# A change to a kernel

A Trainium2 kernel in Tile for eight cores. Each change is traced through the code before it is run; then its result is given, and at the end why.

## The inputs

From the reference program:

~~~python
D_MODEL = 1024
BATCH = 1
SEQ = 512
DEPTH = 2
DEC_BATCH = 1
DEC_SEQ = 1024
PAST_LEN = 128
HEAD_DIM = 64
GRID_W = 64
A_HEADS = 8
A_KV_HEADS = 2
A_ROPE_THETA = 10000.0
A_Q_BLOCK = 128
B_HEADS = 8
B_PATTERNS = ((128, 1), (512, 4), (2048, 16))
B_ROPE_THETA = 500000.0
B_ROPE_DIMS = HEAD_DIM // 4
B_Q_BLOCK = 64
C_HEADS = 12
C_WIN_H = 8
C_WIN_W = 16
D_GROUPS = 4
D_GROUP_DIM = 64
A_WIDTH = A_HEADS * HEAD_DIM
A_KV_WIDTH = A_KV_HEADS * HEAD_DIM
B_WIDTH = B_HEADS * HEAD_DIM
C_WIDTH = C_HEADS * HEAD_DIM
D_WIDTH = D_GROUPS * D_GROUP_DIM
AB_SPLITS = (A_WIDTH, A_KV_WIDTH, A_KV_WIDTH, A_WIDTH, B_WIDTH, B_WIDTH, B_WIDTH, B_WIDTH)
AB_IN = sum(AB_SPLITS)
AB_OUT = A_WIDTH + B_WIDTH
CD_SPLITS = (C_WIDTH, C_WIDTH, C_WIDTH, C_WIDTH, D_WIDTH, D_WIDTH)
CD_IN = sum(CD_SPLITS)
CD_OUT = C_WIDTH + D_WIDTH
N_EVEN = (DEPTH + 1) // 2
N_ODD = DEPTH // 2
EPS = 1e-6
NEG_INF = -1e30
kernel_name = 'hybrid_bidir_encoder_two_groups'
_drawn_inputs = setup_float32
def setup_float32(seed: int = 0) -> dict:
    key = jax.random.key(0)
    ks = jax.random.split(key, 16)
    f32 = jnp.float32
    d = D_MODEL
    return {
        'x_prompt': jax.random.normal(ks[0], (BATCH, SEQ, d), f32),
        'x_sample': jax.random.normal(ks[1], (DEC_BATCH, DEC_SEQ, d), f32),
        'c_prompt': jax.random.normal(ks[2], (BATCH, d), f32),
        'c_sample': jax.random.normal(ks[3], (DEC_BATCH, d), f32),
        'pre_g': 1.0 + 0.1 * jax.random.normal(ks[4], (DEPTH, d), f32),
        'post_g': 1.0 + 0.1 * jax.random.normal(ks[5], (DEPTH, d), f32),
        'ada_w': 0.3 * d ** -0.5 * jax.random.normal(ks[6], (DEPTH, d, 3 * d), f32),
        'ada_b': 0.01 * jax.random.normal(ks[7], (DEPTH, 3 * d), f32),
        'w_in_ab': d ** -0.5 * jax.random.normal(ks[8], (N_EVEN, d, AB_IN), f32),
        'w_out_ab': AB_OUT ** -0.5 * jax.random.normal(ks[9], (N_EVEN, AB_OUT, d), f32),
        'qn_a': 1.0 + 0.1 * jax.random.normal(ks[10], (N_EVEN, HEAD_DIM), f32),
        'kn_a': 1.0 + 0.1 * jax.random.normal(ks[11], (N_EVEN, HEAD_DIM), f32),
        'w_in_cd': d ** -0.5 * jax.random.normal(ks[12], (N_ODD, d, CD_IN), f32),
        'w_out_cd': CD_OUT ** -0.5 * jax.random.normal(ks[13], (N_ODD, CD_OUT, d), f32),
        'rpb_c': 0.1 * jax.random.normal(ks[14], (N_ODD, C_HEADS, 2 * C_WIN_H - 1, 2 * C_WIN_W - 1), f32),
        'lin_d': D_WIDTH ** -0.5 * jax.random.normal(ks[15], (N_ODD, D_WIDTH, D_WIDTH), f32),
    }
def setup_float32(seed=0):
    import zlib
    import numpy as np
    out = dict(_drawn_inputs(seed))
    spreads = {}
    factors = {'ada_b': 3.288, 'qn_a': 8.0, 'kn_a': 8.0, 'rpb_c': 8.0}
    for name, (base, spread) in spreads.items():
        noise = np.random.default_rng([zlib.crc32(name.encode()), seed]).standard_normal(out[name].shape)
        drawn = base * np.exp(spread * noise) if base else spread * noise
        out[name] = __import__('jax').numpy.asarray(drawn.astype(out[name].dtype))
    for name, factor in factors.items():
        out[name] = (out[name] * factor).astype(out[name].dtype)
    return out
def setup_inputs():
    return {k: jnp.asarray(v).astype(jnp.bfloat16) for k, v in setup_float32(0).items()}
~~~

## The kernel

This version passes the check below. Parts that the changes do not touch are left out, as marked.

~~~python
import math
import numpy as np
import ml_dtypes
from concourse import mybir
import concourse.bass as bass
BF = mybir.dt.bfloat16
F32 = mybir.dt.float32
AF = mybir.ActivationFunctionType
AX = mybir.AxisListType
OP = mybir.AluOpType
NEG = -1e30
EPS = 1e-6
G8 = [list(range(8))]
def input_shard_spec():
    return {
        "ada_w": (None, None, ("core_a", "core_b", "hbm")),
        "ada_b": (None, ("core_a", "core_b", "hbm")),
    }
def _bf(a):
    return np.ascontiguousarray(np.asarray(a, np.float64)).astype(np.float32).astype(ml_dtypes.bfloat16)
def _ln2_pair():
    best = None
    for ka in range(128):
        a = 1.0 + ka / 128.0
        b = float(_bf([math.log(2.0) / a])[0])
        e = abs(a * b - math.log(2.0))
        if best is None or e < best[0]:
            best = (e, a, b)
    return best[1], best[2]
def _consts():
    I = np.eye(128)
    J = I[::-1]
# ... lines 33 to 42 left out
    RA = np.zeros((64, 64))
# ... lines 44 to 46 left out
    RB = np.zeros((64, 64))
    for d in range(16):
        RB[(d + 8) % 16, d] = 1
    Z = np.zeros((64, 64))
# ... lines 51 to 60 left out
    def m23(R, ch):
        tq = 512 * ch + 4 * np.arange(128)
        tk = 4 * np.arange(16 * R)
        d = np.abs(tq[:, None] - tk[None, :])
        cnt = (d <= 256).astype(int) + (d % 16 == 0)
        return np.choose(cnt, [NEG, 0.0, lb])
# ... lines 67 to 84 left out
    def order(R):
        if R == 16:
            return [(i // 8, i % 8) for i in range(128)]
        return [((i % 64) // 8, 8 * (i // 64) + i % 8) for i in range(128)]
    def cmask(R):
# ... lines 90 to 94 left out
        def blk(qb, kb, edge):
            ccols = []
            for qr, qc in od:
                r0 = min(max(qr - 4, 0), R - 8)
                rv = (krev >= r0) & (krev < r0 + 8)
                Q = qb * cb + qc
                K = kb * cb + kcev
                c0 = min(max(Q - 8, 0), 48) if edge else Q - 8
                cv = (K >= c0) & (K < c0 + 16)
                ccols.append(np.where(rv & cv, 0.0, NEG))
            return np.stack(ccols, 0)[::-1, ::-1]
        nb = 64 // cb
# ... lines 107 to 112 left out
        def loc(hi):
            o = []
            for q in range(nl):
                row = std
                if hi == 0 and q == 0:
                    row = [ng] + e0
                if hi == 1 and q == nl - 1:
                    row = e1 + [ng]
                o.append(row)
            if nl == 4:
                o = [o[0], o[1], o[3]]
            return [b for row in o for b in row]
# ... lines 125 to 130 left out
_C = _consts()
_FIRST = ["I", "ONE"]
_SMALL = ["O64", "R1", "NI", "IA", "BM", "M23S", "M23P", "J", "C64", "S64"]
_ROPE = ["COS1", "SIN1"]
def _dft():
    tS = np.array([w * 64 + r * 8 + c for r in range(8) for w in range(16) for c in range(8)])
    tP = np.array([w * 64 + r * 8 + c for r in range(8) for w in range(8) for c in range(8)])
    aS = 2 * np.pi * ((tS[:, None] * tS[None, :]) % 1024) / 1024
    aP = 2 * np.pi * ((tP[:, None] * tP[None, :]) % 512) / 512
    S = np.stack([np.cos(aS), -np.sin(aS)]) / 32.0
    P = np.stack([np.cos(aP), -np.sin(aP)]) / math.sqrt(512.0)
    return _bf(S), _bf(P)
def kernel(tc, ins, outs):
    nc = tc.nc
    V, A_, P_, T_, S_ = nc.vector, nc.scalar, nc.gpsimd, nc.tensor, nc.sync
# ... lines 146 to 151 left out
    sb = es.enter_context(tc.tile_pool(name="sb", bufs=1))
    wk = es.enter_context(tc.tile_pool(name="wk", bufs=2))
    pp = es.enter_context(tc.tile_pool(name="pp", bufs=2, space=bass.MemoryType.PSUM))
    A_.preload_act_table_set("natural_log_exp_and_others")
    def after(ins_, dep):
        tc.add_manual_dep(ins_.ins, dep.ins.name, mybir.DependencyInfo(mybir.DependencyClass.Sync, mybir.DependencyReason.DATA),
                          reason="load order")
        return ins_
    def behind(ins_, dep):
        tc.add_manual_dep(ins_.ins, dep.ins.name, mybir.DependencyInfo(mybir.DependencyClass.NoSync, mybir.DependencyReason.DATA),
                          reason="issue order")
        return ins_
    ahead, lastmm, strict = [None], [None], [False]
    paced = []
    def pace(ins_):
        if len(paced) >= 2:
            after(ins_, paced[-2])
        paced.append(ins_)
        return ins_
    def ps_s():
        return pp.tile([128, 1024], F32, tag="s", name="ps_s")
    def ps_o():
        return pp.tile([128, 512], F32, tag="o", name="ps_o")
    def ps_p(dt=F32, n=512):
        return pp.tile([128, n], dt, tag="p", name="ps_p")
    def mm(out, l, r, st=True, sp=True, skip=False):
        prev = lastmm[0]
        lastmm[0] = T_.matmul(out, lhsT=l, rhs=r, start=st, stop=sp, skip_group_check=skip)
        if strict[0]:
            behind(lastmm[0], prev)
        elif ahead[0] is not None:
            behind(lastmm[0], ahead[0])
        return lastmm[0]
    TK = (64, 128)
    NS = (512, 1024)
    XP = sb.tile([64, 1024], BF, tag="XP", name="XP")
    S_.dma_start(out=XP[:], in_=ins["x_prompt"][0].rearrange("(r c) d -> r c d", c=64)[:, bass.ds(pid * 8, 8), :])
    K = {}
    def load_consts(eng, names, nm):
        ws = [_C[k].shape[1] for k in names]
        d = nc.inline_tensor(_bf(np.concatenate([_C[k] for k in names], 1)), name="cst_" + nm)
        t = sb.tile([128, sum(ws)], BF, name="cst" + nm)
        i = eng.dma_start(out=t[:], in_=d[:, :])
        K["all_" + nm] = t
        o = 0
        for k, w in zip(names, ws):
            K[k] = t[:, o:o + w]
            o += w
        return i
    vc = sb.tile([16, 128], BF, name="vc")
    A_.dma_start(out=vc[0:8, :], in_=ins["c_prompt"][0].rearrange("(k p) -> k p", p=128))
    A_.dma_start(out=vc[8:16, :], in_=ins["c_sample"][0].rearrange("(k p) -> k p", p=128))
    load_consts(A_, _FIRST, "first")
    vr = sb.tile([38, 128], BF, name="vr")
    A_.dma_start(out=vr[32:38, :], in_=ins["ada_b"].rearrange("l (k p) -> (l k) p", p=128))
    A_.dma_start(out=vr[0:16, :], in_=ins["pre_g"].rearrange("l (k p) -> (l k) p", p=128))
    A_.dma_start(out=vr[16:32, :], in_=ins["post_g"].rearrange("l (k p) -> (l k) p", p=128))
    adwt = sb.tile([128, 2, 8, 384], BF, tag="DS", name="adwt")
    adw = [adwt[:, 0], adwt[:, 1]]
    S_.dma_start(out=adw[0], in_=ins["ada_w"][0].rearrange("(k p) c -> p k c", p=128))
    gq = sb.tile([128, 1], F32, name="gq")
    gk = sb.tile([128, 1], F32, name="gk")
    gqb = sb.tile([128, 1], BF, name="gqb")
    gkb = sb.tile([128, 1], BF, name="gkb")
    V.memset(gqb[:], 1.0)
    V.memset(gkb[:], 1.0)
    A_.dma_start(out=gqb[0:64, :], in_=ins["qn_a"][0].rearrange("(p o) -> p o", o=1))
    A_.dma_start(out=gkb[0:64, :], in_=ins["kn_a"][0].rearrange("(p o) -> p o", o=1))
    V.tensor_scalar(gq[:], gqb[:], 0.125, None, op0=OP.mult)
    V.tensor_copy(gk[:], gkb[:])
    epst = sb.tile([128, 1], F32, name="epst")
    V.memset(epst[:], EPS)
    epsq = sb.tile([128, 1], F32, name="epsq")
    V.memset(epsq[0:64], EPS)
    V.memset(epsq[64:128], 1.0)
    W0 = sb.tile([128, 8, 512], BF, tag="W", name="W0")
    wab = ins["w_in_ab"][0].rearrange("(k p) c -> p k c", p=128)
    offs = [(0, pid), (1280, pid), (512, hi), (1792, pid), (768, pid), (2816, pid), (640, hi), (2304, pid)]
    def load_w0(i):
        o, m = offs[i]
        return S_.dma_start(out=W0[:, :, i * 64:i * 64 + 64], in_=wab[:, :, bass.ds(m * 64 + o, 64)])
    load_w0(0)
    load_w0(1)
    XS = sb.tile([128, 1024], BF, tag="XS", name="XS")
    S_.dma_start(out=XS[:], in_=ins["x_sample"][0].rearrange("(r c) d -> r c d", c=64)[:, bass.ds(pid * 8, 8), :])
    X = (XP, XS)
    evP = sb.tile([128, 8, 512], BF, tag="evP", name="evP")
    evS = sb.tile([128, 2, 8, 512], BF, tag="evS", name="evS")
    def ag(dst, src, stream):
        with tc.collective(replica_groups=G8, shared_outs=[dst], sems=1, stream=stream) as cc:
            inc = cc.remote_dma_broadcast_einops(dst, src, remote_sem=cc.sems[0], repeat="R p f -> S p R f")
            cc.wait_inc(cc.sems[0], inc, acquire=[dst])
    def gather(s, xn):
        if s == 0:
            ag(evP[:], xn[:].rearrange("p k t -> p (k t)"), "P")
        else:
            for kh in range(2):
                ag(evS[:, kh], xn[:, 4 * kh:4 * kh + 4].rearrange("p k t -> p (k t)"), f"S{kh}")
    def hsrc(s, k, r=None):
        if s == 0:
            v = evP[:, :, k * 64:(k + 1) * 64]
        else:
            v = evS[:, k // 4, :, (k % 4) * 128:(k % 4 + 1) * 128]
        return v if r is None else v[:, r]
    pv = ps_p(BF, 1024)
    T_.transpose(pv[:, 0:16], vc[:], K["I"][0:16, 0:16])
    cx = sb.tile([128, 16], F32, name="cx")
    V.tensor_scalar(cx[:], pv[:, 0:16], -40.0, None, op0=OP.max)
    cs = sb.tile([128, 16], F32, name="cs")
    A_.activation(cs[:], cx[:], AF.Exp, scale=-1.0)
    V.tensor_scalar(cs[:], cs[:], 1.0, None, op0=OP.add)
    V.reciprocal(cs[:], cs[:])
    csl = sb.tile([128, 2, 8], BF, name="csl")
    V.tensor_tensor(csl[:].rearrange("p a b -> p (a b)"), cs[:], cx[:], op=OP.mult)
    pv = ps_p(BF, 1024)
    T_.transpose(pv[:, 0:38], vr[:], K["I"][0:38, 0:38])
    vec = sb.tile([128, 38], F32, name="vec")
    V.tensor_copy(vec[:], pv[:, 0:38])
    mods = []
    def mod_l(l):
        ps = ps_p()
        for b in range(3):
            for k in range(8):
                mm(ps[:, b * 2:b * 2 + 2], adw[l][:, k, b * 128:(b + 1) * 128], csl[:, :, k], k == 0, k == 7)
        mine = sb.tile([128, 3, 2], F32, name=f"mm{l}")
        V.tensor_tensor(mine[:], ps[:, 0:6].rearrange("p (b c) -> p b c", c=2),
                        vec[:, 32 + 3 * l:35 + 3 * l].unsqueeze(2).broadcast_to([128, 3, 2]), op=OP.add)
        allm = sb.tile([128, 8, 6], F32, name=f"ma{l}")
        ag(allm[:], mine[:].rearrange("p b c -> p (b c)"), "M")
        mv = allm[:].rearrange("p r (b c) -> p (r b) c", c=2)
        sh = mv[:, 0:8, :]
        Aw = sb.tile([128, 8, 2], F32, name=f"Aw{l}")
        V.tensor_scalar(Aw[:], mv[:, 8:16, :], 1.0, None, op0=OP.add)
        V.tensor_tensor(Aw[:], Aw[:], vec[:, 8 * l:8 + 8 * l].unsqueeze(2).broadcast_to([128, 8, 2]), op=OP.mult)
        Gw = sb.tile([128, 8, 2], F32, name=f"Gw{l}")
        V.tensor_tensor(Gw[:], mv[:, 16:24, :], vec[:, 16 + 8 * l:24 + 8 * l].unsqueeze(2).broadcast_to([128, 8, 2]), op=OP.mult)
        mods.append((sh, Aw, Gw))
    def rms_col(src, tk, nm):
        junk = wk.tile([128, 1024], BF, tag="sq", name="junk", bufs=1)
        ss = sb.tile([128, 1], F32, name=nm)
        A_.activation(junk[0:tk], src, AF.Square, accum_out=ss[0:tk])
        A_.activation(ss[0:tk], ss[0:tk], AF.Ln, bias=epst[0:tk], scale=1.0 / 1024)
        A_.activation(ss[0:tk], ss[0:tk], AF.Exp, scale=-0.5)
        return ss[0:tk]
    def flip(src, tk):
        pt = ps_p(BF, 1024)
        for k in range(8):
            t = T_.transpose(pt[:, k * tk:(k + 1) * tk], src[0:tk, k * 128:(k + 1) * 128], K["I"][0:tk, 0:tk])
            if ahead[0] is not None:
                behind(t, ahead[0])
        return pt
    def x_norm(s):
        tk = TK[s]
        ss = rms_col(X[s][:], tk, f"ss{s}")
        xh = wk.tile([128, 1024], BF, tag="pT", name="xh", bufs=3)
        V.tensor_scalar(xh[0:tk], X[s][:], ss, None, op0=OP.mult)
        return flip(xh, tk)
    def x_copy(s, pt):
        xn = wk.tile([128, 8, TK[s]], BF, tag=f"xn{s}", name="xn", bufs=1)
        cp = V.tensor_copy(xn[:], pt[:, 0:8 * TK[s]].rearrange("p (k t) -> p k t", k=8))
        return xn, cp
# ... lines 313 to 319 left out
    rope = sb.tile([128, 2, 1024], BF, tag="rope", name="rope")
    after(S_.dma_start(out=rope[:], in_=rope_d[:, :].rearrange("p (a b) -> p a b", a=2)), cpP)
    for i in (6, 7, 4, 5):
        after(load_w0(i), cpP)
    warm = ps_s()
    fc = K["ONE"]
    for i in range(24):
        w = mm(warm[:, 0:256], fc, K["all_first"][:, 0:256])
        if i == 0:
            after(w, cpP)
    ptS = x_norm(1)
    def aug(nm, n, v):
        t = sb.tile([65, n], BF, name=nm)
        P_.memset(t[64:65, :], v)
        return t
    qA = [aug(f"qA{s}", NS[s], 0.0) for s in range(2)]
    qB = [aug(f"qB{s}", NS[s], 0.0) for s in range(2)]
    kA = [aug(f"kA{s}", NS[s], 1.0) for s in range(2)]
    kB = [aug(f"kB{s}", NS[s], 1.0) for s in range(2)]
    VAB = [sb.tile([128, NS[s] // 128, 192], BF, tag=f"VAB{s}", name=f"VAB{s}") for s in range(2)]
    VN = [sb.tile([128, NS[s] // 128, 128], BF, tag=f"VN{s}", name=f"VN{s}") for s in range(2)]
    for s in range(2):
        P_.memset(VAB[s][:, :, 64:128], 1.0)
        P_.memset(VN[s][:, :, 0:64], 1.0)
    gt = [sb.tile([128, NS[s]], BF, tag=f"gt{s}", name=f"gt{s}") for s in range(2)]
    def proj(rhs, W, col, m=128, n=512, po=ps_p):
        ps = po()
        for k in range(8):
            mm(ps[0:m, 0:n], W[:, k, col:col + m], rhs(k), k == 0, k == 7)
        return ps
    def gate_evac(ps, dst, m=128, n=512):
        gv = wk.tile([128, 512], BF, tag="gv", name="gv")
        V.tensor_scalar(gv[0:m, 0:n], ps, -40.0, None, op0=OP.max)
        ex = wk.tile([128, 512], F32, tag="t2", name="ex")
        A_.activation(ex[0:m, 0:n], gv[0:m, 0:n], AF.Exp, scale=-1.0)
        A_.activation(ex[0:m, 0:n], ex[0:m, 0:n], AF.Ln, bias=1.0)
        sg = wk.tile([128, 512], BF, tag="eg", name="sg")
        A_.activation(sg[0:m, 0:n], ex[0:m, 0:n], AF.Exp, scale=-1.0)
        P_.tensor_tensor(dst, gv[0:m, 0:n], sg[0:m, 0:n], op=OP.mult)
    hnP = sb.tile([128, 8, 512], BF, tag="WUU", name="hnP")
    hnS = sb.tile([128, 8, 1024], BF, tag="Wo1", name="hnS")
    def l0_h(s):
        sh, Aw, _ = mods[0]
        hn = hnP if s == 0 else hnS
        for k in range(8):
            o = hn[:, k, :].rearrange("p (w r c) -> p w r c", r=8, c=8)
            i = hsrc(s, k).rearrange("p r (w c) -> p w r c", c=8)
            if s == 1 and k in (2, 5):
                A_.activation(o, i, AF.Identity, bias=sh[:, k, s:s + 1], scale=Aw[:, k, s:s + 1])
            else:
                r = V.tensor_scalar(o, i, Aw[:, k, s:s + 1], sh[:, k, s:s + 1], op0=OP.mult, op1=OP.add)
        return r
    def weave(*gens):
        gens = [[w, g] for w, g in gens]
        while gens:
            for e in list(gens):
                for _ in range(e[0]):
                    try:
                        next(e[1])
                    except StopIteration:
                        gens.remove(e)
                        break
    def run(g):
        for _ in g:
            pass
    def l0_qk(c):
        s = 0 if c == 0 else 1
        h = max(c - 1, 0)
        hn = hnP if s == 0 else hnS[:, :, 512 * h:512 * h + 512]
        sl = slice(512 * h, 512 * h + 512)
        rhs = lambda k: hn[:, k, :]
        aux = []
        for i, (col, g) in enumerate(((0, gq), (128, gk))):
            ps = proj(rhs, W0, col)
            sq = wk.tile([128, 512], BF, tag="eg", name="sqq")
            A_.activation(sq[:], ps[:], AF.Square)
            qs = wk.tile([128, 512], BF, tag="qs", name="qs")
            V.tensor_scalar(qs[:], ps[:], g[:], None, op0=OP.mult)
            t1 = wk.tile([128, 512], F32, tag="t1", name="t1")
            P_.tensor_tensor(t1[:], qs[:], rope[:, 0, sl], op=OP.mult)
            aux.append((sq, qs, t1))
            yield
        for i, (sq, qs, t1) in enumerate(aux):
            da, db = (qA, qB) if i == 0 else (kA, kB)
            mr = ps_s()
            mq, pr = mr[:, 0:512], mr[:, 512:1024]
            mm(mq, K["O64"], sq[:])
            mm(pr, K["R1"], qs[:])
            rinv = wk.tile([128, 512], F32, tag="rq", name="rq", bufs=1)
            A_.activation(rinv[:], mq, AF.Ln, bias=epsq[:])
            A_.activation(rinv[:], rinv[:], AF.Exp, scale=-0.5)
            t2 = wk.tile([128, 512], F32, tag="t2", name="t2")
            V.tensor_tensor(t2[:], pr, rope[:, 1, sl], op=OP.mult)
            V.tensor_tensor(t1[:], t1[:], t2[:], op=OP.add)
            V.tensor_tensor(da[s][0:64, sl], t1[0:64], rinv[0:64], op=OP.mult)
            A_.copy(db[s][0:64, sl], t1[64:128])
            yield
    def l0_vg(c):
        s = 0 if c == 0 else 1
        h = max(c - 1, 0)
        hn = hnP if s == 0 else hnS[:, :, 512 * h:512 * h + 512]
        sl = slice(512 * h, 512 * h + 512)
        rhs = lambda k: hn[:, k, :]
        for q0 in range(0, 4, 2):
            pv_ = ps_p()
            for q in range(2):
                for k in range(8):
                    mm(pv_[:, q * 128:(q + 1) * 128], hn[:, k, q0 + q:512:4], W0[:, k, 384:512], k == 0, k == 7)
            for j in range(2):
                for k in range(8):
                    mm(pv_[:, 256 + j * 64:256 + (j + 1) * 64], hn[:, k, (q0 + j) * 128:(q0 + j + 1) * 128], W0[:, k, 448:512], k == 0, k == 7)
            dst = VAB[s][:, 4 * h + q0:4 * h + q0 + 2, :].rearrange("p t (a d) -> p t a d", d=64)
            V.tensor_copy(dst[:, :, 0::2, :], pv_[:, 0:256].rearrange("p (q a d) -> p q a d", q=2, a=2))
            A_.copy(VN[s][:, 4 * h + q0:4 * h + q0 + 2, 64:128], pv_[:, 256:384].rearrange("p (q d) -> p q d", q=2))
            yield
        gate_evac(proj(rhs, W0, 256)[:], gt[s][:, sl])
        yield
    def rows_to(dst, mt, n0, n):
        for i in range(n):
            mm(dst[64:65, i * 128:(i + 1) * 128], mt[:, n0 + i:n0 + i + 1], K["NI"])
    def attnA_max(s):
        n = NS[s]
        nt = n // 128
        m = wk.tile([128, 8], BF, tag="mA", name="mA")
        for i in range(nt):
            ps = ps_s()
            for j in range(n // 512):
                mm(ps[:, j * 512:(j + 1) * 512], qA[s][:, i * 128:(i + 1) * 128], kA[s][:, j * 512:(j + 1) * 512])
            V.reduce_max(m[:, i:i + 1], ps[:, 0:n], axis=AX.X)
            yield
        for b in range(n // 512):
            pr = ps_p()
            rows_to(pr, m, 4 * b, 4)
            A_.copy(qA[s][64:65, b * 512:(b + 1) * 512], pr[64:65, :])
        yield
    def attnA(s):
        n = NS[s]
        nt = n // 128
        os_ = [ps_o() for _ in range(n // 512)]
        for t in range(nt):
            c, q = t // 4, t % 4
            ps = ps_s()
            for j in range(n // 512):
                mm(ps[:, j * 512:(j + 1) * 512], kA[s][:, 512 * c + q:512 * c + 512:4], qA[s][:, j * 512:(j + 1) * 512])
            pT = wk.tile([128, 1024], BF, tag="pT", name="pT", bufs=3)
# ... lines 465 to 470 left out
    r1row = sb.tile([65, 1024], BF, tag="r1row", name="r1row")
    def attnB_parts(s):
        n = NS[s]
        R = n // 64
        nt = n // 128
        nh = n // 512
        m1 = wk.tile([128, 8], BF, tag="mB1", name="mB1")
        m2 = wk.tile([128, 8], BF, tag="mB2", name="mB2")
        q_, k_ = qB[s], kB[s]
        W = 16 * R
        def win(j):
            w = min(max(2 * j - 1, 0), R - 4)
            return w * 64, (w - (2 * j - 1)) * 64 + 64
        def cls(t, q, g=None):
            return t[:, q:n:4] if g is None else t[:, 512 * g + q:512 * g + 512:4]
        mk = (lambda c: K["M23S"][:, c * 256:(c + 1) * 256]) if s == 1 else (lambda c: K["M23P"])
        for g in range(nh):
            ps = ps_s()
            for jj in range(4):
                j = 4 * g + jj
                w, bo = win(j)
                o = ps[:, jj * 256:(jj + 1) * 256]
                mm(o, q_[:, 128 * j:128 * j + 128], k_[:, w:w + 256], True, False)
                mm(o, K["I"], K["BM"][:, bo:bo + 256], False, True)
            V.reduce_max(m1[:, 4 * g:4 * g + 4], ps[:].rearrange("p (a b) -> p a b", a=4), axis=AX.X)
            yield
            ps = ps_s()
            for q in range(4):
                o = ps[:, q * W:(q + 1) * W]
                mm(o, cls(q_, q, g), cls(k_, q), True, False)
                mm(o, K["IA"], mk(g), False, True)
            V.reduce_max(m2[:, 4 * g:4 * g + 4], ps[:, 0:4 * W].rearrange("p (a b) -> p a b", a=4), axis=AX.X)
            yield
        for g in range(nh):
            pr = ps_p()
            rows_to(pr, m1, 4 * g, 4)
            A_.copy(r1row[64:65, g * 512:(g + 1) * 512], pr[64:65, :])
            pr = ps_p()
            rows_to(pr, m2, 4 * g, 4)
            qv = q_[64:65, g * 512:(g + 1) * 512].rearrange("p (i q) -> p q i", q=4)
            V.tensor_tensor(qv, pr[64:65, :].rearrange("p (q i) -> p q i", q=4),
                            r1row[64:65, g * 512:(g + 1) * 512].rearrange("p (i q) -> p q i", q=4), op=OP.min)
        yield "max"
        os_ = [ps_o() for _ in range(nh)]
        first = [True] * nh
        for g in range(nh):
            ps = ps_s()
            for q in range(4):
                o = ps[:, q * W:(q + 1) * W]
                mm(o, cls(k_, q, g), cls(q_, q), True, False)
                mm(o, K["IA"], mk(g), False, True)
            pT = wk.tile([128, 1024], BF, tag="pT", name="pT", bufs=3)
            A_.activation(pT[:, 0:4 * W], ps[:, 0:4 * W], AF.Exp)
            for q in range(4):
                for b in range(nh):
                    mm(os_[b][:, q:512:4], VAB[s][:, 4 * g + q, 64:192], pT[:, q * W + b * 128:q * W + b * 128 + 128],
                       first[b], False, True)
                    first[b] = False
            yield
        for g in range(nh):
            ps = ps_s()
            for jj in range(4):
                j = 4 * g + jj
                w, bo = win(j)
                o = ps[:, jj * 256:(jj + 1) * 256]
                mm(o, k_[:, 128 * j:128 * j + 128], q_[:, w:w + 256], True, False)
                mm(o, K["I"], K["BM"][:, bo:bo + 256], False, True)
            pT = wk.tile([128, 1024], BF, tag="pT", name="pT", bufs=3)
            A_.activation(pT[:], ps[:], AF.Exp)
            for jj in range(4):
                j = 4 * g + jj
                w, _ = win(j)
                for b in range(nh):
# ... lines 544 to 547 left out
                    mm(os_[b][:, x0 - 512 * b:x1_ - 512 * b], VN[s][:, j, :],
                       pT[:, jj * 256 + x0 - w:jj * 256 + x1_ - w], False, last, True)
            yield
        stash(s, os_, 64)
        yield
    def upto_max(g):
        for v in g:
            if v == "max":
                return
            yield
    stg = [(sb.tile([128, NS[s]], BF, tag=f"rd{s}", name=f"rd{s}"), sb.tile([128, NS[s]], BF, tag=f"ot{s}", name=f"ot{s}")) for s in range(2)]
    def stash(s, os_, lo):
        rd, ot = stg[s]
        for b, o in enumerate(os_):
            sl = slice(b * 512, (b + 1) * 512)
            ld = wk.tile([128, 512], F32, tag="t1", name="ld")
            A_.activation(ld[lo:lo + 64], o[64 - lo:128 - lo, :], AF.Ln)
            V.tensor_tensor(ot[lo:lo + 64, sl], o[lo:lo + 64, :], gt[s][lo:lo + 64, sl], op=OP.mult)
            A_.activation(rd[lo:lo + 64, sl], ld[lo:lo + 64], AF.Exp, scale=-1.0)
    def mix0(s):
        rd, ot = stg[s]
        mt = sb.tile([128, 8, TK[s]], BF, tag=f"mx{s}", name=f"mx{s}")
        for b in range(NS[s] // 512):
            sl = slice(b * 512, (b + 1) * 512)
            V.tensor_tensor(mt[:, :, b * 64:(b + 1) * 64].rearrange("p r (w c) -> p w r c", c=8),
                            ot[:, sl].rearrange("p (w r c) -> p w r c", r=8, w=8),
                            rd[:, sl].rearrange("p (w r c) -> p w r c", r=8, w=8), op=OP.mult)
        return mt
    def a2a(pairs, stream):
        with tc.collective(replica_groups=G8, shared_outs=[d for d, _ in pairs], sems=len(pairs), stream=stream) as cc:
            incs = [cc.remote_dma_broadcast_einops(d, s_, remote_sem=cc.sems[i], rearrange="R P S F -> S P R F")
                    for i, (d, s_) in enumerate(pairs)]
            for i, (d, _) in enumerate(pairs):
                cc.wait_inc(cc.sems[i], incs[i], acquire=[d])
    Wo0 = sb.tile([128, 8, 1024], BF, tag="Wo0", name="Wo0")
    x1t = [sb.tile([TK[s], 1024], BF, name=f"x1t{s}") for s in range(2)]
    Gb = {}
    def gate_rows(l):
        gw = wk.tile([128, 2, 8], BF, tag="gw", name="gw")
# ... lines 587 to 589 left out
        gr = wk.tile([16, 128], BF, tag="eg", name="gr")
        V.tensor_copy(gr[:], pg[0:16, 0:128])
        scr = nc.dram_tensor(f"gate_scr{l}", [2, 1024], BF, kind="Internal")
        S_.dma_start(out=scr[:, :].rearrange("s (k p) -> (s k) p", p=128), in_=gr[:])
        for s in range(2):
            g = sb.tile([128, 1024], BF, tag=f"Gb{s}", name=f"Gb{l}{s}")
            S_.dma_start(out=g[:], in_=scr[s:s + 1, :].broadcast_to([128, 1024]))
            Gb[l, s] = g
    def out_norm(l, s, lhs, W, res, dst, psum=None):
# ... lines 599 to 609 left out
        junk = wk.tile([128, 1024], BF, tag="sq", name="junk", bufs=1)
        yg = wk.tile([128, 1024], BF, tag="z", name="yg", bufs=1)
        s2 = sb.tile([128, 2], F32, name=f"so{l}{s}")
# ... lines 613 to 619 left out
        A_.activation(ss, ss, AF.Ln, bias=epst[0:tk], scale=1.0 / 1024)
        A_.activation(ss, ss, AF.Exp, scale=-0.5)
# ... lines 622 to 625 left out
    def l0_out(s, mt):
        tk = TK[s]
        rc = sb.tile([128, 8, tk], BF, tag=f"rc{s}", name=f"rc{s}")
# ... lines 629 to 631 left out
        on = out_norm(0, s, lambda i: rc[:, i, :], Wo0, X[s], x1t[s])
# ... lines 633 to 636 left out
        yield
        run(on)
        ss = rms_col(x1t[s][:], tk, f"sn{s}")
        xh = wk.tile([128, 1024], BF, tag="sq", name="xh", bufs=1)
        V.tensor_scalar(xh[0:tk], x1t[s][:], ss, None, op0=OP.mult)
        yield
        pt = flip(xh, tk)
        h = wk.tile([128, 8, tk], BF, tag=f"xn{s}", name="h", bufs=1)
        for k in range(8):
            src = pt[:, k * tk:(k + 1) * tk]
            if s == 0 or k % 4 != 3:
                hdone[0] = V.tensor_scalar(h[:, k], src, Aw1[:, k, s:s + 1], sh1[:, k, s:s + 1], op0=OP.mult, op1=OP.add)
            else:
                A_.activation(h[:, k], src, AF.Identity, bias=sh1[:, k, s:s + 1], scale=Aw1[:, k, s:s + 1])
# ... lines 651 to 663 left out
    after(S_.dma_start(out=adw[1], in_=ins["ada_w"][1].rearrange("(k p) c -> p k c", p=128)), mark0)
    for half in range(2):
        after(S_.dma_start(out=Wo0[64 * half:64 * half + 64],
                           in_=ins["w_out_ab"][0, 512 * half:512 * half + 512, :].rearrange("(r p) d -> p r d", p=64)), mark0)
    bP, bS = attnB_parts(0), attnB_parts(1)
    def seqn(*gens):
        for g in gens:
            yield from g
# ... lines 672 to 686 left out
    ahead[0] = lastmm[0]
    run(aM)
    next(bM)
    ahead[0] = lastmm[0]
    next(bM)
    next(outP)
    run(bM)
    W1 = sb.tile([128, 8, 704], BF, tag="W1", name="W1")
    wcd = ins["w_in_cd"][0].rearrange("(k p) c -> p k c", p=128)
# ... lines 696 to 698 left out
        pace(after(S_.dma_start(out=W1[:, :, i * 64:i * 64 + 64], in_=wcd[:, :, bass.ds(o, 64)]), mark0))
    WUU = sb.tile([128, 2, 2048], BF, tag="WUU", name="WUU")
    WU = WUU[:, 0].rearrange("p (k c) -> p k c", k=8)
    pace(after(S_.dma_start(out=WU, in_=wcd[:, :, 3072:3328]), mark1))
    LIN = sb.tile([128, 2, 64], BF, name="LIN")
    after(S_.dma_start(out=LIN[:], in_=ins["lin_d"][0].rearrange("(t p) e -> p t e", p=128)[:, :, bass.ds(lo4 * 64, 64)]), mark1)
    seld = nc.inline_tensor(np.array([[1, 0]] * 4 + [[0, 1]] * 4, np.float32), name="cst_sel")
    selt = sb.tile([128, 2], F32, name="selt")
    S_.dma_start(out=selt[:], in_=seld[bass.ds(pid, 1), :].broadcast_to([128, 2]))
    sel, nsel = selt[:, 0:1], selt[:, 1:2]
    cm_d = nc.inline_tensor(_bf(_C["CM"]), name="cst_cm")
    cl_d = nc.inline_tensor(_bf(_C["CL"]), name="cst_cl")
    zer_d = nc.inline_tensor(_bf(np.zeros((1, 832))), name="cst_zer")
    TB = []
    def tables(u):
        rp = sb.tile([1, 15, 31], BF, name=f"rp{u}")
        hsel = pid if u == 0 else lo4 + 8
        after(S_.dma_start(out=rp[:], in_=ins["rpb_c"][0, bass.ds(hsel, 1)]), mark1)
        pad = sb.tile([1, 15, 64], BF, tag="Tt", name=f"pad{u}")
        P_.memset(pad[:], 0.0)
        P_.tensor_copy(pad[:, :, 0:31], rp[:])
        scr = nc.dram_tensor(f"rpb_scr{u}", [36 * 64], BF, kind="Internal")
        scv = scr[:].rearrange("(o f) -> o f", o=1)
        after(S_.dma_start(out=scv[:, 0:512], in_=zer_d[:, 0:512]), mark1)
        after(S_.dma_start(out=scv[:, 1472:2304], in_=zer_d[:, 0:832]), mark1)
        S_.dma_start(out=scv[:, 512:1472], in_=pad[:].rearrange("o a b -> o (a b)"))
        tb = []
        for s in range(2):
            R = 8 if s == 0 else 16
            gpb = 128 // R // 8
            T = sb.tile([128, R * 64], BF, tag="Tt", name=f"T{u}{s}")
# ... lines 730 to 734 left out
            if u == 0:
                B = sb.tile([128, 896], BF, name=f"TB{u}{s}")
                after(S_.dma_start(out=B[:], in_=cm_d[:, s * 896:(s + 1) * 896]), mark1)
                order = (0, 1, 2, 1, 2, 0, 1)
            else:
                w0, w1 = ((0, 768), (768, 1920))[s]
                B = sb.tile([128, w1 - w0], BF, name=f"TB{u}{s}")
# ... lines 742 to 744 left out
            for i, d in enumerate(order):
                sl = slice(i * 128, i * 128 + 128)
                tt = P_.tensor_tensor(B[:, sl].rearrange("p (g w c) -> p g w c", w=R, c=8), Tv[:, d * gpb:(d + 1) * gpb],
                                 B[:, sl].rearrange("p (g w c) -> p g w c", w=R, c=8), op=OP.add)
                if hdone[0] is not None:
                    behind(tt, hdone[0])
            tb.append(B)
# ... lines 752 to 756 left out
    DS = sb.tile([128, 2, 8, 512], BF, tag="DS", name="DS")
    DP = sb.tile([128, 2, 4, 256], BF, tag="rope", name="DP")
    for a in range(2):
        pace(after(S_.dma_start(out=DP[:, a], in_=dP_d[a * 512:(a + 1) * 512, bass.ds(hi * 256, 256)].rearrange("(k p) f -> p k f", p=128)), mark2))
        for b in range(0, 8, 4):
            pace(after(S_.dma_start(out=DS[:, a, b:b + 4], in_=dS_d[a * 1024 + b * 128:a * 1024 + (b + 4) * 128, bass.ds(hi * 512, 512)].rearrange("(k p) f -> p k f", p=128)), mark2))
    Wo1 = sb.tile([128, 8, 1024], BF, tag="Wo1", name="Wo1")
    wout1 = ins["w_out_cd"][0]
    for b in range(0, 4, 2):
        pace(after(S_.dma_start(out=Wo1[:, b:b + 2], in_=wout1[128 * b:128 * b + 256, :].rearrange("(i p) d -> p i d", p=128)), mark2))
    pace(after(S_.dma_start(out=Wo1[0:64, 4:8], in_=wout1[768:1024, :].rearrange("(i p) d -> p i d", p=64)), mark2))
    pace(after(S_.dma_start(out=Wo1[64:128, 4:8], in_=wout1[512:768, :].rearrange("(i p) d -> p i d", p=64)), mark2))
    def fuse_lin():
        pm = ps_p()
        for t in range(2):
            mm(pm[:, t * 128:t * 128 + 64], K["C64"], LIN[:, t, :])
            mm(pm[:, t * 128 + 64:t * 128 + 128], K["S64"], LIN[:, t, :])
        MF = sb.tile([128, 2, 128], BF, name="MF")
        V.tensor_copy(MF[:].rearrange("p a b -> p (a b)"), pm[:, 0:256])
        WUT = WUU[:, 1].rearrange("p (t d) -> p t d", t=2)
        for t in range(2):
            pu = ps_p(BF, 1024)
            for k in range(8):
                T_.transpose(pu[:, k * 128:(k + 1) * 128], WU[:, k, t * 128:(t + 1) * 128], K["I"])
            V.tensor_copy(WUT[:, t], pu[:])
            yield
        for hh in range(2):
            pw = ps_p()
            for kk in range(4):
                k = 4 * hh + kk
                for t in range(2):
                    mm(pw[:, kk * 128:(kk + 1) * 128], WUT[:, t, k * 128:(k + 1) * 128], MF[:, t, :], t == 0, t == 1)
            V.tensor_copy(W1[:, 4 * hh:4 * hh + 4, 576:704], pw[:].rearrange("p (a b) -> p a b", a=4))
            yield
# ... lines 791 to 797 left out
    ahead[0] = lastmm[0]
    run(outP)
    tables(1)
    weave((2, aS), (1, fuse_lin()))
    run(bS)
    mtS = mix0(1)
    VL, VM = [None, None], [None, None]
    def l1_vtiles(s):
        nb = NS[s] // 128
        VL[s] = sb.tile([128, nb, 320], BF, tag=f"VAB{s}", name=f"VL{s}")
        VM[s] = sb.tile([128, nb // 2, 128], BF, tag=f"VN{s}", name=f"VM{s}")
        P_.memset(VL[s][:, :, 64:128], 1.0)
        P_.memset(VM[s][:, :, 0:64], 1.0)
    g1t = [sb.tile([64, NS[s]], BF, tag=f"rd{s}", name=f"g1t{s}") for s in range(2)]
    g2t = [None, None]
    def back(t):
        return t.rearrange("p (b t) -> p b t", t=128)[:, :, ::-1]
    def l1_project(s):
        n = NS[s]
        tk = TK[s]
        half = n // 2
        P_.memset(qA[s][64:65, :], 0.0)
        P_.memset(qB[s][64:65, 0:half], 0.0)
        q1, k1, q2, k2 = qA[s], kA[s], qB[s], kB[s]
        nr = 512 // tk
        rhsb = [lambda k, b=b: hsrc(s, k)[:, b * nr:(b + 1) * nr] for b in range(n // 512)]
        nb = n // 512
        pA, pB = ps_s(), ps_s()
        for kh in range(2):
            for b in range(nb):
                for pt, col in ((pA, 0), (pB, 128)):
                    for k in range(4 * kh, 4 * kh + 4):
                        mm(pt[:, 512 * b:512 * b + 512], W1[:, k, col:col + 128], rhsb[b](k), k == 0, k == 7)
                if s == 1:
                    yield
        for b in range(nb):
            sl = slice(b * 512, (b + 1) * 512)
            V.tensor_scalar(back(q1[0:64, sl]), pA[0:64, sl].rearrange("p (b t) -> p b t", t=128), 0.125, None, op0=OP.mult)
        A_.copy(k1[0:64, :], pA[64:128, 0:n])
        yield
        for b in range(n // 512):
            sl = slice(b * 512, (b + 1) * 512)
            ps = pB[:, sl]
            gate_evac(ps[0:64], g1t[s][:, sl], 64)
            kk = ps[64:128]
            if s == 0:
                A_.copy(k2[0:64, 0:128], kk[:, 128:256])
                A_.copy(k2[0:64, 384:512], kk[:, 256:384])
                V.tensor_scalar(k2[0:64, 128:384], kk[:, 0:256], sel[0:64], None, op0=OP.mult)
                V.scalar_tensor_tensor(k2[0:64, 128:384], kk[:, 256:512], nsel[0:64], k2[0:64, 128:384], op0=OP.mult, op1=OP.add)
            elif b == 0:
                A_.copy(k2[0:64, 0:128], kk[:, 384:512])
                V.tensor_scalar(k2[0:64, 128:640], kk, sel[0:64], None, op0=OP.mult)
            else:
                A_.copy(k2[0:64, 640:768], kk[:, 0:128])
                V.scalar_tensor_tensor(k2[0:64, 128:640], kk, nsel[0:64], k2[0:64, 128:640], op0=OP.mult, op1=OP.add)
            yield
        rhs = lambda k: hsrc(s, k)[:, bass.ds(hi * 4, 4)]
        ps = proj(rhs, W1, 256, 64, half, ps_o if s else ps_p)
        V.tensor_scalar(back(q2[0:64, 0:half]), ps[0:64, 0:half].rearrange("p (b t) -> p b t", t=128), 0.125, None, op0=OP.mult)
        yield
    def l1_gates(s):
        half = NS[s] // 2
        rhs = lambda k: hsrc(s, k)[:, bass.ds(hi * 4, 4)]
        g2t[s] = sb.tile([128, half], BF, tag=f"gt{s}", name=f"g2t{s}")
        uf[s] = sb.tile([128, 8, TK[s]], BF, tag=f"ot{s}", name=f"uf{s}")
        P_.memset(uf[s][:], 0.0)
        gate_evac(proj(rhs, W1, 320, 128, half)[:, 0:half], g2t[s][:], 128, half)
        yield
    def v_evac(s, i0, ni, pv_):
        (A_.copy if s else V.tensor_copy)(VL[s][:, i0:i0 + ni, 0:64], pv_[:, :, 0:64])
        A_.copy(VL[s][:, i0:i0 + ni, 128:320], pv_[:, :, 64:256])
    def l1_values(s):
        nb = NS[s] // 128
        l1_vtiles(s)
        if s == 1:
            for i0 in range(0, nb, 2):
                p = ps_p()
                for i in range(2):
                    if i:
                        yield
                    for k in range(8):
                        mm(p[:, i * 256:(i + 1) * 256], hsrc(1, k, i0 + i), W1[:, k, 448:704], k == 0, k == 7)
                v_evac(s, i0, 2, p[:].rearrange("p (i f) -> p i f", i=2))
                yield
        else:
            vz = []
            for j in range(2):
                ps = proj(lambda k: hsrc(0, k), W1, 448 + 128 * j)
                t = wk.tile([128, 512], BF, tag="qs", name="vz")
                (A_.copy if j else V.tensor_copy)(t[:], ps[:])
                vz.append(t)
                yield
            p = ps_p(BF, 1024)
            for i in range(4):
                for j in range(2):
                    w = T_.transpose(p[:, i * 256 + j * 128:i * 256 + j * 128 + 128], vz[j][:, i * 128:(i + 1) * 128], K["I"])
                    if ahead[0] is not None:
                        behind(w, ahead[0])
            v_evac(s, 0, 4, p[:].rearrange("p (i f) -> p i f", i=4))
        hb = nb // 2
        vm = VM[s][:, :, 64:128]
        V.tensor_scalar(vm, VL[s][:, 0:hb, 128:192], sel, None, op0=OP.mult)
        V.scalar_tensor_tensor(vm, VL[s][:, hb:nb, 128:192], nsel, vm, op0=OP.mult, op1=OP.add)
        yield
    def attnC_max(q, k, qn, kn, nbr, bias, vt, po, sc):
        m = wk.tile([128, 8], BF, tag="mA", name="mA")
        for r in range(qn):
            ks = nbr(r)
            ps = ps_s()
            nk = len(ks)
            mm(ps[:, 0:128 * nk], q[:, r * 128:(r + 1) * 128], k[:, ks[0] * 128:(ks[0] + nk) * 128])
            B, x = bias(r, ks[0])
            V.tensor_tensor_reduce(out=ps[:, 0:128 * nk], in0=ps[:, 0:128 * nk], in1=B[:, x * 128:(x + nk) * 128],
                                   scale=1.0, scalar=-3e38, op0=OP.add, op1=OP.max, accum_out=m[:, r:r + 1])
            yield
        for b in range(0, qn, 4):
            w = min(4, qn - b)
            pr = ps_p()
            rows_to(pr, m, b, w)
            A_.copy(q[64:65, b * 128:(b + w) * 128], pr[64:65, 0:w * 128])
        yield
    def attnC(q, k, qn, kn, nbr, bias, vt, po, sc):
        os_ = [(po(), min(512, qn * 128 - 512 * b)) for b in range((qn * 128 + 511) // 512)]
        pTs = {}
        def pvq(r):
            o = os_[r // 4][0][:, (r % 4) * 128:(r % 4 + 1) * 128]
            ks = nbr(r)
            for i, kb in enumerate(ks):
                pT, q0, off = pTs[kb]
                mm(o, vt(kb), pT[:, off + (r - q0) * 128:off + (r - q0 + 1) * 128], i == 0, i == len(ks) - 1)
        wid = [128 * sum(kb in nbr(r) for r in range(qn)) for kb in range(kn)]
        groups, kb = [], 0
        while kb < kn:
            two = kb + 1 < kn and (sc is ps_s or wid[kb] + wid[kb + 1] <= 512)
            groups.append([kb, kb + 1] if two else [kb])
            kb += len(groups[-1])
        done = 0
        for grp in groups:
            ps = sc()
            w0 = wid[grp[0]]
            base = 512 - w0 if sc is ps_s else 0
            tot = sum(wid[kb] for kb in grp)
            pT = wk.tile([128, 768], BF, tag="pT", name="pC", bufs=3)
            for j, kb in enumerate(grp):
                qs = [r for r in range(qn) if kb in nbr(r)]
                nq = len(qs)
                o = ps[:, base + j * w0:base + j * w0 + 128 * nq]
                mm(o, k[:, kb * 128:(kb + 1) * 128], back(q[:, qs[0] * 128:(qs[0] + nq) * 128]), True, False, True)
                for i, r in enumerate(qs):
                    B, x = bias(r, kb)
                    mm(o[:, i * 128:(i + 1) * 128], B[:, x * 128:(x + 1) * 128], K["J"], False, True, True)
                pTs[kb] = (pT, qs[0], j * w0)
            A_.activation(pT[:, 0:tot], ps[:, base:base + tot], AF.Exp)
# ... lines 952 to 959 left out
    def attn1(s):
        nb = NS[s] // 128
        B = TB[0][s]
        def bias(qb, kb):
            if qb == 0:
                return B, 3 + kb
            if qb == nb - 1:
                return B, 5 + kb - (nb - 2)
            return B, kb - qb + 1
        return (qA[s], kA[s], nb, nb, lambda r: [j for j in (r - 1, r, r + 1) if 0 <= j < nb], bias,
                lambda kb: VL[s][:, kb, 0:128], ps_o, ps_s if s else ps_p)
    def attn2(s):
        nl = NS[s] // 256
        B = TB[1][s]
        def bias(q, kb):
            row = q if s == 0 else (0, 1, 1, 2)[q]
            return B, 3 * row + kb - q
        def vt(kb):
            if kb == 0:
                return VL[s][:, nl - 1, 64:192]
            if kb == nl + 1:
                return VL[s][:, nl, 64:192]
            return VM[s][:, kb - 1, :]
        return qB[s], kB[s], nl, nl + 2, lambda r: [r, r + 1, r + 2], bias, vt, ps_p if s else ps_o, ps_s if s else ps_p
    def fourier(s):
        D = DP if s == 0 else DS
        nb = NS[s] // 128
        half = NS[s] // 2
        o = ps_p()
        for r in range(nb):
            for a in range(2):
                mm(o[0:64, 0:half], VL[s][:, r, 192 + a * 64:256 + a * 64], D[:, a, r, :],
                   r == 0 and a == 0, r == nb - 1 and a == 1)
            yield
        return o
    def l1_attn1(s):
        tk = TK[s]
        os1 = yield from attnC(*attn1(s))
        mt1 = sb.tile([64, 8, tk], BF, tag=f"mx{s}", name=f"m1{s}")
        m1f = mt1[:].rearrange("p r t -> p (r t)")
        for b, (o, w) in enumerate(os1):
            sl = slice(b * 512, b * 512 + w)
            lt = wk.tile([64, 512], F32, tag="t1", name="lt")
            A_.activation(lt[:, 0:w], o[64:128, 0:w], AF.Ln)
            t = wk.tile([64, 512], BF, tag="qs", name="t")
            V.tensor_tensor(t[:, 0:w], o[0:64, 0:w], g1t[s][:, sl], op=OP.mult)
            e = wk.tile([64, 512], BF, tag="eg", name="e")
            A_.activation(e[:, 0:w], lt[:, 0:w], AF.Exp, scale=-1.0)
            V.tensor_tensor(m1f[:, sl], t[:, 0:w], e[:, 0:w], op=OP.mult)
        rc1 = sb.tile([64, 8, tk], BF, tag=f"rc{s}", name=f"rd{s}")
        a2a([(rc1[:], mt1[:])], "PS"[s] + "b")
        rca[s] = sb.tile([128, 8, tk], BF, tag=f"rca{s}", name=f"rca{s}")
        V.tensor_copy(rca[s][0:64, 0:4], rc1[:, 0::2])
        rdone[s] = V.tensor_copy(rca[s][64:128, 0:4], rc1[:, 1::2])
        yield
    rca, rdone, tdone = [None, None], [None, None], [None, None]
    def l1_fourier(s):
        half = NS[s] // 2
        od = yield from fourier(s)
        ft = V.tensor_tensor(uf[s][0:64, bass.ds(hi * 4, 4)].rearrange("p r t -> p (r t)"), od[0:64, 0:half], g2t[s][0:64, :], op=OP.mult)
        if s == 1:
            behind(ft, tdone[s])
        yield
    uf = [None, None]
    def l1_attn2(s):
        n = NS[s]
        half = n // 2
        tk = TK[s]
        os2 = yield from attnC(*attn2(s))
        o2 = os2[0][0]
        lt = wk.tile([128, 512], F32, tag="t1", name="lt")
        t = wk.tile([128, 512], BF, tag="qs", name="t")
        e = wk.tile([128, 512], BF, tag="eg", name="e")
        A_.activation(lt[64:128, 0:half], o2[0:64, 0:half], AF.Ln)
        tt = V.tensor_tensor(t[64:128, 0:half], o2[64:128, 0:half], g2t[s][64:128, :], op=OP.mult)
        if s == 1:
            behind(tt, rdone[s])
        tdone[s] = tt
        A_.activation(e[64:128, 0:half], lt[64:128, 0:half], AF.Exp, scale=-1.0)
        mt2 = uf[s]
        V.tensor_tensor(mt2[64:128, bass.ds(hi * 4, 4)].rearrange("p r t -> p (r t)"), t[64:128, 0:half], e[64:128, 0:half], op=OP.mult)
        yield "mixed"
        rc2 = sb.tile([128, 8, tk], BF, tag=f"re{s}", name=f"re{s}")
        a2a([(rc2[:], mt2[:])], "PS"[s] + "c")
        V.tensor_tensor(rca[s][:, 4:8], rc2[:, 0:4], rc2[:, 4:8], op=OP.add)
        yield
    def l1_out(s):
        tk = TK[s]
        fm = wk.tile([128, 1024], BF, tag="xn1", name="fm", bufs=1)
        if s == 0:
            fin = [sb.tile([tk, 8, 512], BF, tag=t, name="fin0" + t) for t in ("evP", "WUU")]
        else:
            f1 = sb.tile([tk, 2, 8, 512], BF, tag="evS", name="fin1")
            fin = [f1[:, 0], f1[:, 1]]
        dv = outs[s][0].rearrange("(w c) d -> w c d", c=64)
        on = out_norm(1, s, lambda i: rca[s][:, i, :], Wo1, x1t[s], fm, ps_o if s else ps_p)
        for _ in range(5):
            next(on)
            yield
        for dh in on:
            sl = slice(512 * dh, 512 * dh + 512)
            ag(fin[dh][:], fm[0:tk, sl], f"{'PS'[s]}{dh}f")
            for r in range(8):
                eng = S_ if s == 0 or r % 2 == 0 else A_
                eng.dma_start(out=dv[:, r * 8:r * 8 + 8, sl], in_=fin[dh][:, r, :])
    outS = l0_out(1, mtS)
    next(outS)
# ... lines 1067 to 1070 left out
    ahead[0] = lastmm[0]
    next(outS)
    next(outS)
    run(prP)
    next(vP)
    ahead[0] = lastmm[0]
    run(outS)
    ahead[0] = lastmm[0]
    run(vP)
    run(attnC_max(*attn1(0)))
    run(attnC_max(*attn2(0)))
    run(l1_gates(0))
    gate_rows(1)
    pa = seqn(l1_attn1(0), l1_fourier(0), l1_attn2(0))
    next(pa)
    for _ in l1_project(1):
        ahead[0] = lastmm[0]
        for _ in range(2):
            next(pa, None)
    strict[0] = True
    def turns(order, **gens):
        for nm in order.split():
            next(gens[nm], None)
    po = l1_out(0)
    m1, m2, vv, gg = attnC_max(*attn1(1)), attnC_max(*attn2(1)), l1_values(1), l1_gates(1)
    turns("p m p g m p v m p v m v m v m v m v m v n n r v n n v n o o", p=pa, m=m1, n=m2, v=vv, g=gg, r=m1, o=po)
    run(pa)
    run(vv)
    run(m1)
    run(m2)
    a1, a2, ff = l1_attn1(1), l1_attn2(1), l1_fourier(1)
    turns("a o a o a o a a b f f o b f f b f f b f f f", a=a1, b=a2, o=po, f=ff)
    run(po)
    run(ff)
    run(a2)
    run(l1_out(1))
    es.close()
~~~

## The check

Each version is built for the chip and then run in the instruction-level simulator with its race detector on. The run must end, and the outputs must be finite and agree with the reference within bounds. A version can fail by a data race, a semaphore race, a deadlock, NaN or inf, wrong values, a read of memory that it has not written, or a refusal by the build. The simulator fills memory that was never written with NaN and refuses most reads of bytes that still belong to an earlier tile. Tile gives a tile its slot at its first write; tiles of one tag take their slots in the order in which the code first writes them, while other ready work may be reordered; a deadlock over slots is found when the kernel is built.

## Change 1, to the kernel above

~~~diff
--- before.py
+++ after.py
@@ -347,9 +347,13 @@
         for k in range(8):
             mm(ps[0:m, 0:n], W[:, k, col:col + m], rhs(k), k == 0, k == 7)
         return ps
-    def gate_evac(ps, dst, m=128, n=512):
+    def gate_evac(ps, dst, m=128, n=512, later=False):
         gv = wk.tile([128, 512], BF, tag="gv", name="gv")
         V.tensor_scalar(gv[0:m, 0:n], ps, -40.0, None, op0=OP.max)
+        if later:
+            return gv
+        silu(gv, dst, m, n)
+    def silu(gv, dst, m=128, n=512):
         ex = wk.tile([128, 512], F32, tag="t2", name="ex")
         A_.activation(ex[0:m, 0:n], gv[0:m, 0:n], AF.Exp, scale=-1.0)
         A_.activation(ex[0:m, 0:n], ex[0:m, 0:n], AF.Ln, bias=1.0)
@@ -833,24 +837,21 @@
         for b in range(nb):
             sl = slice(b * 512, (b + 1) * 512)
             V.tensor_scalar(back(q1[0:64, sl]), pA[0:64, sl].rearrange("p (b t) -> p b t", t=128), 0.125, None, op0=OP.mult)
+        kk = pB[64:128]
+        if s == 0:
+            A_.copy(k2[0:64, 0:128], kk[:, 128:256])
+            A_.copy(k2[0:64, 384:512], kk[:, 256:384])
+        else:
+            A_.copy(k2[0:64, 0:128], kk[:, 384:512])
+            A_.copy(k2[0:64, 640:768], kk[:, 512:640])
         A_.copy(k1[0:64, :], pA[64:128, 0:n])
-        yield
-        for b in range(n // 512):
-            sl = slice(b * 512, (b + 1) * 512)
-            ps = pB[:, sl]
-            gate_evac(ps[0:64], g1t[s][:, sl], 64)
-            kk = ps[64:128]
-            if s == 0:
-                A_.copy(k2[0:64, 0:128], kk[:, 128:256])
-                A_.copy(k2[0:64, 384:512], kk[:, 256:384])
-                V.tensor_scalar(k2[0:64, 128:384], kk[:, 0:256], sel[0:64], None, op0=OP.mult)
-                V.scalar_tensor_tensor(k2[0:64, 128:384], kk[:, 256:512], nsel[0:64], k2[0:64, 128:384], op0=OP.mult, op1=OP.add)
-            elif b == 0:
-                A_.copy(k2[0:64, 0:128], kk[:, 384:512])
-                V.tensor_scalar(k2[0:64, 128:640], kk, sel[0:64], None, op0=OP.mult)
-            else:
-                A_.copy(k2[0:64, 640:768], kk[:, 0:128])
-                V.scalar_tensor_tensor(k2[0:64, 128:640], kk, nsel[0:64], k2[0:64, 128:640], op0=OP.mult, op1=OP.add)
+        mid = k2[0:64, 128:128 + half]
+        V.tensor_scalar(mid, kk[:, 0:half], sel[0:64], None, op0=OP.mult)
+        V.scalar_tensor_tensor(mid, kk[:, half:n], nsel[0:64], mid, op0=OP.mult, op1=OP.add)
+        gvs = [gate_evac(pB[0:64, b * 512:(b + 1) * 512], None, 64, later=True) for b in range(nb)]
+        yield
+        for b in range(nb):
+            silu(gvs[b], g1t[s][:, b * 512:(b + 1) * 512], 64)
             yield
         rhs = lambda k: hsrc(s, k)[:, bass.ds(hi * 4, 4)]
         ps = proj(rhs, W1, 256, 64, half, ps_o if s else ps_p)
@@ -913,7 +914,7 @@
             yield
         for b in range(0, qn, 4):
             w = min(4, qn - b)
-            pr = ps_p()
+            pr = ps_o() if sc is ps_s else ps_p()
             rows_to(pr, m, b, w)
             A_.copy(q[64:65, b * 128:(b + w) * 128], pr[64:65, 0:w * 128])
         yield
@@ -1092,14 +1093,11 @@
         for nm in order.split():
             next(gens[nm], None)
     po = l1_out(0)
+    a1, a2, ff = l1_attn1(1), l1_attn2(1), l1_fourier(1)
     m1, m2, vv, gg = attnC_max(*attn1(1)), attnC_max(*attn2(1)), l1_values(1), l1_gates(1)
-    turns("p m p g m p v m p v m v m v m v m v m v n n r v n n v n o o", p=pa, m=m1, n=m2, v=vv, g=gg, r=m1, o=po)
+    turns("p m p g m p v m p v m v m v m v m v n n r v n n v n a o o", p=pa, m=m1, n=m2, v=vv, g=gg, r=m1, o=po, a=a1)
     run(pa)
-    run(vv)
-    run(m1)
-    run(m2)
-    a1, a2, ff = l1_attn1(1), l1_attn2(1), l1_fourier(1)
-    turns("a o a o a o a a b f f o b f f b f f b f f f", a=a1, b=a2, o=po, f=ff)
+    turns("o a o a o a b a f f o f b f f b f f b f", a=a1, b=a2, o=po, f=ff)
     run(po)
     run(ff)
     run(a2)
~~~

### Trace

1. Hunks, in order.
 - `gate_evac` gains `later`; its Exp/Ln/Exp/multiply tail becomes `silu` (tags "gv", "t2", "eg").
 - `l1_project`: the per-block loop goes. All k2 evacuations and the gate clamps on pB (tag "s", two banks) now come before one yield; `silu` follows per block.
 - `attnC_max`: `pr` moves from tag "p" to tag "o" when `sc is ps_s`, which is stream 1.
 - Main order: a1, a2 and ff are created earlier; the first turns string loses one "m v" pair and gains "a"; `run(vv)`, `run(m1)` and `run(m2)` are removed; the second turns string is reordered.

2. Is `silu` equal to the old tail? With `later=False`, `silu(gv, dst, m, n)` runs the same four instructions on the same slices. With `later=True` the clamped tile returns. For stream 1, `gvs` holds two "gv" tiles and that tag has `bufs=2`; both are read by `silu` before the next `gate_evac` call, which is in `l1_gates(1)`. The pa pieces woven in between contain no `gate_evac`. Closed.

3. Do the new k2 slices match the old ones?
 - s=0: n=512, half=256, mid = k2[128:384]. It takes kk[0:256] times sel, then adds kk[256:512] times nsel. The edge copies are kk[128:256] and kk[256:384], as before.
 - s=1: half=512, mid = k2[128:640], from kk[0:512] and kk[512:1024]. The edges are kk[384:512] to k2[0:128] and kk[512:640] to k2[640:768]. The old b=1 slice `kk[:, 0:128]` started at column 512 of pB, so the bytes are identical.
 - `scalar_tensor_tensor` has one PSUM tensor, and its other tensor `mid` is in SBUF. The Trainium skill allows a VectorE instruction at most one tensor input from PSUM, so this is legal.
 - A [64, 512] fp32 operand fills one bank. kk[:, half:n] begins at column 512 for s=1, so each instruction stays inside one bank; for s=0 both halves are in the first bank. Same-bank ACT and DVE accesses on one tile are ordered by Tile. Closed.

4. Can tag "o" deadlock? It has two slots of one bank. For stream 1, m2's rows take a "o" tile, written by `rows_to` and read by `A_.copy`, so it is released without any later tile. `l1_attn1(1)` then takes two "o" tiles through `po()` at the first "a". `l1_out(0)` passes ps_p for s=0, so it stays off "o". `attn2(0)` takes one "o" tile inside pa. That tile is released by its own readers and needs nothing from a1. Lines 952 to 959, with the yields of `attnC`, are left out, so pa's exact end is not countable. No cycle is seen in the printed lines.

5. How many steps does each generator need, and how many does it get? The new first string is p m p g m p v m p v m v m v m v m v n n r v n n v n a o o.
 - m1 = `attnC_max(*attn1(1))`: qn=8 gives eight yields in the score loop; the rows follow on the ninth `next`. The "m" tokens number 7 and "r" is one more: 8 in total. The old string had 8 plus r, 9 in total.
 - m2: qn=4, so four scores and the rows at the fifth; the "n" tokens number 5. Complete up to its last yield.
 - gg: one step reaches its only yield, with everything issued.
 - vv = `l1_values(1)`: i0 = 0, 2, 4, 6, two yields each (`if i: yield`, and after `v_evac`), so 8; the VM lines follow on the ninth `next`. The "v" tokens sit at positions 7, 10, 12, 14, 16, 18, 22 and 25: 8 in total. The old string had 9.

6. What does the missing m1 step lose? `rows_to(pr, m, b, w)` and `A_.copy(q[64:65, ...])` for qA[1] are never issued, for either block. qA[1][64:65] was written by `P_.memset(qA[s][64:65, :], 0.0)` in `l1_project`, so the bytes are defined. The row only shifts each query's scores before Exp, and numerator and denominator scale alike. With no shift, Exp sees raw scores; the inputs suggest moderate sizes, with no head normalisation and rpb of spread 0.8. Overflow is not shown. This is a lost stabiliser, not in itself a proven failure.

7. What does the missing vv step lose? The first trip allocates `VM[s]` and writes `P_.memset(VM[s][:, :, 0:64], 1.0)`. Trips 1 to 8 write VL[1], pair by pair: trip 2 evacuates tiles 0 and 1, and trip 8 evacuates 6 and 7 and stops at its yield. Only after that come

 `V.tensor_scalar(vm, VL[s][:, 0:hb, 128:192], sel, ...)` and `V.scalar_tensor_tensor(vm, ...)` with `vm = VM[s][:, :, 64:128]`.

 Is vv resumed anywhere later? The second `turns` call passes only a, o, b and f, and then `run(po)`, `run(ff)`, `run(a2)`, `run(l1_out(1))` follow. `run(vv)` was deleted. So the columns 64:128 of all four VM[1] blocks have no writer.

8. Are those bytes read? `attn2(1)` has nl=4, and for kb 1 to 4 `vt` returns `VM[s][:, kb - 1, :]`, all 128 columns. `pvq` uses it as the stationary operand: `mm(o, vt(kb), pT[...])`. For r=0, ks = [0, 1, 2]: kb=0 reads VL, then kb=1 reads VM[:, 0] and kb=2 reads VM[:, 1]; for r=3, kb=3 and 4 read VM[:, 2] and VM[:, 3]. `pvq` is the only printed writer of the output tile os2 that `l1_attn2` reads, though its call is among the left-out lines. VM[1] has tag "VN1", the slot of VN[1], whose columns 64:128 were written by `l0_vg`. So the bytes still belong to the earlier tile, and no line under the name VM[1] ever writes them.

9. Remaining places. The "a" steps need qA[1], kA[1] and VL[1][:, :, 0:128]; eight v steps complete VL[1], so these are written. In the second string there are 4 further "a" steps, so 5 in all, as before; `rdone[1]` is set by the printed body after the attention, before `behind(tt, rdone[s])` if the four b steps keep the old position. f has 8 steps and the ninth comes in `run(ff)`, after the fourth b that sets `tdone[1]`. Nothing earlier fails here.

10. Weighing. The k2 and gate regrouping holds, and the "o" move shows no cycle. The dropped row maximum leaves defined zeros. The dropped ninth vv step leaves half of VM[1] without a writer on every schedule, and the second attention of stream 1 reads it. The forecast is a refused read of bytes of an earlier tile, met in `attn2(1)`.

Verdict before the run: it reads memory that it has not written, or goes out of bounds (chance of passing: 4 in 100).

### Result

The version read memory that it had not written, or went out of bounds.

~~~text
concourse.bass_interp.WorkerFailure: Worker process crashed during simulation: 1 (exit code 1), 2 (exit code 1), 3 (exit code 1), 4 (exit code 1), 5 (exit code 1), 6 (exit code 1), 7 (exit code 1), 8 (exit code 1)
Worker 1 raised RuntimeError: Attempt to read data for sbuf tensor VM1_1796 (id: 227) accessed memory that's potentially conflicting with
- VN1_291 (line 340, id: 49)
(The other workers' errors are in this exception's `raised`, and on stderr.)
~~~

## Trying a fix

Steps 7 and 8 found this: `VM1_1796` (id 227) is read where `VN1_291` (line 340, id 49) still owns bytes. The first turns string must supply the ninth "v" and, against step 6's slip, m1's ninth step, both before "a"; restoring `run(m1)` would come too late.

~~~diff
--- before.py
+++ after.py
@@ -1096,5 +1096,5 @@
     a1, a2, ff = l1_attn1(1), l1_attn2(1), l1_fourier(1)
     m1, m2, vv, gg = attnC_max(*attn1(1)), attnC_max(*attn2(1)), l1_values(1), l1_gates(1)
-    turns("p m p g m p v m p v m v m v m v m v n n r v n n v n a o o", p=pa, m=m1, n=m2, v=vv, g=gg, r=m1, o=po, a=a1)
+    turns("p m p g m p v m p v m v m v m v m v m v n n r v n n v n a o o", p=pa, m=m1, n=m2, v=vv, g=gg, r=m1, o=po, a=a1)
     run(pa)
     turns("o a o a o a b a f f o f b f f b f f b f", a=a1, b=a2, o=po, f=ff)
~~~

The string now gives vv nine steps, m1 eight scores and the rows at "r", and m2 five steps, all before "a". VM[1] is fully written, and nothing useful lay in the removed runs. The risk is "o": a1 may hold both slots before pa ends. pa has had 21 steps and likely needs about 14, so attn2(0) should be finished. The left-out lines of `attnC` leave some doubt over this and over "pT". Chance of passing: 88 in 100.

The patched version passed the check.

The run confirms that nine "v" and eight "m" plus "r" pass the check; the patched version was not run on a chip. It cures the fault and gives up the shortened first string, one "m v" pair. `must supply the ninth "v"` before "a" is too strict: `run(vv)` put back ahead of the second string, whose first "b" starts `attn2(1)`, would also serve. About 14 steps for pa is a guess at left-out lines.

## Why change 1 failed

The rule: a generator's lines after a yield are traced only if it is resumed past that yield (code), and the simulator refuses most reads of bytes that still belong to an earlier tile (the check), here the read of `VM[1]` (message), as a matmul's stationary operand (code). Before the change nine "v" and `run(vv)` both protected the `vm` lines. A chip would be harmed too: those columns would hold layer 0's `VN[1]` values, finite but wrong for the attention (not run).

The trace in hindsight. Steps 5, 7 and 8 decided it. The recounts agree: "m" 7 plus "r" makes 8 of 9, "n" 5, later "a" 4, "b" 4, "f" 8. The second fault, found in step 6, is that the maxima of `m1` are computed but never copied into row 64 of `qA[1]`; it is real in the failing version and absent from the patched version; its effect alone was not run. Steps 4, 8 and 9 leaned in part on the left-out lines of `attnC`. The patched version keeps the evacuation regrouping and the move of `pr` to tag "o", and passes with them, though no run tested either alone.

To carry over. When a change edits a hand-written order of generator steps and deletes the draining `run(...)` calls, count each generator's yields against its tokens, and list what the code after the last yield reached writes and who reads it.
